# A change to a kernel

A Trainium2 kernel in Tile. Each change is traced through the code before it is run; then its result is given, and at the end why.

## The inputs

From the reference program:

~~~python
D_MODEL = 1024
BATCH = 1
SEQ = 128
DEPTH = 2
DEC_BATCH = 1
DEC_SEQ = 512
PAST_LEN = 128
GRID_W = 64
N_MIXERS = 2
N_POOL_LAYERS = (DEPTH + 1) // 2
N_RET_LAYERS = DEPTH // 2
POOL_WINDOWS = (2, 4, 8, 16)
POOL_GROUPS = 4
POOL_GC = D_MODEL // POOL_GROUPS
RET_HEADS = 4
RET_DK = D_MODEL // RET_HEADS
RET_DV = 2 * RET_DK
RET_HK = RET_HEADS * RET_DK
RET_HV = RET_HEADS * RET_DV
RET_IN = 2 * RET_HK + 2 * RET_HV
RET_CHUNK = 128
D_FF = 4 * D_MODEL
ROPE_BASE = 10000.0
NORM_EPS = 1e-6
GN_EPS = 1e-5
N_MOD = 6
kernel_name = "hybrid_pool_retention_diffusion_step"
_drawn_inputs = setup_inputs
def setup_inputs(seed: int = 0) -> dict:
    key = jax.random.key(seed)
    ks = jax.random.split(key, 20)
    f32 = jnp.float32
    nrm = lambda k, s: jax.random.normal(k, s, f32)
    return {
        "x_prompt": nrm(ks[0], (BATCH, SEQ, D_MODEL)),
        "x_sample": nrm(ks[1], (DEC_BATCH, DEC_SEQ, D_MODEL)),
        "state_ret": 0.5 * nrm(ks[2], (DEC_BATCH, N_RET_LAYERS, 2, RET_HEADS, RET_DK, RET_DV)),
        "c": nrm(ks[3], (DEC_BATCH, D_MODEL)),
        "c_ctx": nrm(ks[4], (D_MODEL,)),
        "w_ada": 0.5 * D_MODEL ** -0.5 * nrm(ks[5], (DEPTH, D_MODEL, N_MOD * D_MODEL)),
        "b_ada": 0.01 * nrm(ks[6], (DEPTH, N_MOD * D_MODEL)),
        "norm_mix_w": 1.0 + 0.05 * nrm(ks[7], (DEPTH, D_MODEL)),
        "norm_mlp_w": 1.0 + 0.05 * nrm(ks[8], (DEPTH, D_MODEL)),
        "pool_w": POOL_GC ** -0.5 * nrm(ks[9], (N_POOL_LAYERS, POOL_GROUPS, POOL_GC, POOL_GC)),
        "pool_b": 0.01 * nrm(ks[10], (N_POOL_LAYERS, POOL_GROUPS, POOL_GC)),
        "pool_scale": 1.0 + 0.1 * nrm(ks[11], (N_POOL_LAYERS, D_MODEL)),
        "ret_w_in": D_MODEL ** -0.5 * nrm(ks[12], (N_RET_LAYERS, D_MODEL, RET_IN)),
        "ret_decay": 5.0 + jnp.arange(RET_HEADS, dtype=f32)[None, None, :]
                     + 0.1 * nrm(ks[13], (N_RET_LAYERS, 2, RET_HEADS)),
        "ret_gn_w": 1.0 + 0.05 * nrm(ks[14], (N_RET_LAYERS, RET_HEADS, RET_DV)),
        "ret_w_out": RET_HV ** -0.5 * nrm(ks[15], (N_RET_LAYERS, RET_HV, D_MODEL)),
        "mlp_w1": D_MODEL ** -0.5 * nrm(ks[16], (DEPTH, D_MODEL, D_FF)),
        "mlp_w2": D_FF ** -0.5 * nrm(ks[17], (DEPTH, D_FF, D_MODEL)),
        "final_norm_w": 1.0 + 0.05 * nrm(ks[18], (D_MODEL,)),
    }
def setup_inputs(seed=0):
    import zlib
    import numpy as np
    out = dict(_drawn_inputs(seed))
    spreads = {}
    factors = {'pool_b': 6.821, 'ret_gn_w': 6.481}
    for name, (base, spread) in spreads.items():
        noise = np.random.default_rng([zlib.crc32(name.encode()), seed]).standard_normal(out[name].shape)
        drawn = base * np.exp(spread * noise) if base else spread * noise
        out[name] = __import__('jax').numpy.asarray(drawn.astype(out[name].dtype))
    for name, factor in factors.items():
        out[name] = (out[name] * factor).astype(out[name].dtype)
    return out
~~~

## The kernel

This version passes the check below. Parts that the changes do not touch are left out, as marked.

~~~python
from contextlib import ExitStack
import numpy as np
import concourse.bass as bass
import concourse.tile as tile
from concourse import mybir
from concourse._compat import with_exitstack
F32 = mybir.dt.float32
F32R = mybir.dt.float32r
I16 = mybir.dt.int16
I32 = mybir.dt.int32
AF = mybir.ActivationFunctionType
ALU = mybir.AluOpType
AX = mybir.AxisListType
PSUM = bass.MemoryType.PSUM
D = 1024
KD = D // 128
SEQ = 128
LAT = 512
GRID_W = 64
ROWS = LAT // GRID_W
DFF = 4096
HEADS = 4
DK = 256
DV = 512
WINDOWS = (2, 4, 8, 16)
NORM_EPS = 1e-6
GN_EPS = 1e-5
TOK = LAT + SEQ
HALF = TOK // 2
HALVES = (slice(0, HALF), slice(HALF, TOK))
PARTS = (((0, slice(0, HALF)),), ((0, slice(0, LAT - HALF)), (1, slice(LAT - HALF, HALF))))
C_ID = 0
C_ROPE = 128
C_N = C_ROPE + 4 * (ROWS + GRID_W)
W_C = 4 * SEQ
W_R = W_C + 4 * GRID_W
SPAN = 2 * ROWS - 2
W_N = W_R + 4 * SPAN
MODES = ("pppp ppvv", "vvgv vgvv", "vvpv vpvg", "vgvg gpvg", "vgpv vpvg")
MODE5 = "s s"
PLAN = ("a2 l a4 w0 a2 w1 v a3 w2 a4 d0 a4 w3 d1 w4 a3 d2 w5 d3 a3 w6 a1 d4 w7 a3 d5 a3 d6 a1 d7",
        "", "a2", "a2", "a2", "a1", "", "", "")
LAG = 1
FIRST = "x x x x x"
LATE = (False, True)
TURN = 5
BACK = 5
OTHER = (0, 4)
AHEAD = 1
FREE = 5
FAST = ((1, 2, 3), (1, 2, 3))
STEPS = (((0, 0, 0, 0, 3, 2, 3, 0), (0, 1, 0, 1, 0, 0, 0, 0)),
         ((), (0, 1, 0, 1, 0, 1, 0, 0)),
         ((), (0, 1, 0, 1, 0, 1, 0, 0)),
         ((), ()))
def constants():
    half, quarter = DK // 2, DK // 4
    freqs = np.float32(10000.0) ** (-np.arange(quarter, dtype=np.float32) / np.float32(quarter))
    freqs = freqs.astype(np.float32)
    tab = np.zeros((128, C_N), np.float32)
    tab[:, C_ID:C_ID + 128] = np.eye(128, dtype=np.float32)
    col = C_ROPE
    for scale in (1.0, DK ** -0.5):
        for n in (ROWS, GRID_W):
            ang = np.arange(n, dtype=np.float32)[None, :] * freqs[:, None]
            c, s = np.cos(ang), np.sin(ang)
            tab[:, col:col + n] = np.concatenate([c, c], 0) * scale
            tab[:, col + n:col + 2 * n] = np.concatenate([-s, s], 0) * scale
            col += 2 * n
    def window(n, w):
        t = np.arange(n)
        lo, hi = np.clip(t - w // 2, 0, n), np.clip(t - w // 2 + w, 0, n)
        return ((t[:, None] >= lo[None, :]) & (t[:, None] < hi[None, :])).astype(np.float32)
    win = np.zeros((128, W_N), np.float32)
    inv = np.zeros((4, TOK), np.float32)
    for g, w in enumerate(WINDOWS):
        p, c, r = window(SEQ, w), window(GRID_W, w), window(ROWS, w)
        win[:, g * SEQ:(g + 1) * SEQ] = p
        win[:, W_C + g * GRID_W:W_C + (g + 1) * GRID_W] = np.concatenate([c, c], 0)
        dist = np.arange(-SPAN // 2 + 1, SPAN // 2 + 1)
        for e in range(2):
            win[64 * e:64 * e + 64, W_R + g * SPAN:W_R + (g + 1) * SPAN] = (
                (e >= dist - w // 2) & (e < dist - w // 2 + w)).astype(np.float32)
        inv[g, :LAT] = (1.0 / (r.sum(0)[:, None] * c.sum(0)[None, :])).reshape(-1)
        inv[g, LAT:] = 1.0 / p.sum(0)
    return tab, win, inv
@with_exitstack
def hybrid_kernel(ctx: ExitStack, tc: tile.TileContext, x_prompt, x_sample, state_ret, c, c_ctx, w_ada, b_ada,
                  norm_mix_w, norm_mlp_w, pool_w, pool_b, pool_scale, ret_w_in, ret_decay, ret_gn_w, ret_w_out,
                  mlp_w1, mlp_w2, final_norm_w, tab, win, inv, y_prompt, y_sample, new_state):
    nc = tc.nc
    V, S, G, T = nc.vector, nc.scalar, nc.gpsimd, nc.tensor
    uid = [0]
    def nm(s):
        uid[0] += 1
        return f"{s}_{uid[0]}"
    const = ctx.enter_context(tc.tile_pool(name="const", bufs=1))
    xp = ctx.enter_context(tc.tile_pool(name="xp", bufs=1))
    hp = ctx.enter_context(tc.tile_pool(name="hp", bufs=1))
    wst = ctx.enter_context(tc.tile_pool(name="wst", bufs=2))
    wsp = ctx.enter_context(tc.tile_pool(name="wsp", bufs=4))
    tmp = ctx.enter_context(tc.tile_pool(name="tmp", bufs=1))
    psum = ctx.enter_context(tc.tile_pool(name="psum", bufs=8, space=PSUM))
    def bank():
        return psum.tile([128, 512], F32, tag="ps", name=nm("ps"))
    def th():
        return t5()[:, 0:HALF]
    def t5():
        return tmp.tile([128, 512], F32, tag="t", name=nm("t"), bufs=7)
    def split(src, hi, lo, sub=V):
        S.copy(hi, src)
        sub.tensor_tensor(lo, src, hi.bitcast(F32), ALU.subtract)
        return hi, lo
    def rsqrt(y, v, t):
        V.tensor_scalar(y.bitcast(I32), v.bitcast(I32), 1, None, ALU.logical_shift_right)
        V.tensor_scalar(y.bitcast(I32), y.bitcast(I32), -1.0, float(0x5f3759df), ALU.mult, ALU.add)
        V.tensor_tensor(t, y, y, ALU.mult)
        V.tensor_tensor(t, t, v, ALU.mult)
        V.scalar_tensor_tensor(t, t, -10.0 / 3.0, t, ALU.add, ALU.mult)
        V.scalar_tensor_tensor(y, t, 5.0, y, ALU.add, ALU.mult)
        V.tensor_tensor(t, y, y, ALU.mult)
        V.scalar_tensor_tensor(t, t, -0.5 * 0.375 ** 3, v, ALU.mult, ALU.mult)
        V.scalar_tensor_tensor(y, t, 1.5 * 0.375, y, ALU.add, ALU.mult)
    extra = []
    def load(src, shape, st=None):
        if not st:
            pool, n = extra[0] if extra else (wst, 2)
            if extra:
                extra.append(extra.pop(0))
            st = pool.tile([128, 2048], F32, tag="wst", name=nm("wst"), bufs=n)
        st = st.rearrange("p (a b) -> p a b", a=shape[0])
        nc.sync.dma_start(out=st, in_=src.rearrange("(k p) n -> p k n", p=128))
        return st
    def split_w(src, sub=V, pool=wsp):
        k, n = src.shape[1:]
        if pool is wsp:
            hi, lo = (pool.tile([128, 1024], F32R, tag=e, name=nm(e), bufs=4) for e in ("whi", "wlo"))
        else:
            both = pool.tile([128, 2048], F32, tag="both", name=nm("both"), bufs=4).bitcast(F32R)
            hi, lo = both[:, 0:1024], both[:, 1024:2048]
        hi, lo = (z.rearrange("p (k n) -> p k n", k=k) for z in (hi, lo))
        return split(src, hi, lo, sub)
    def weights(src, pools=(wsp,), other=0):
        k = src.shape[0] // 128
        wide = 1024 // k
        raw, parts = {}, {}
        def get(j):
            i = j * 128 // wide
            if i not in parts:
                if i // 2 not in raw:
                    raw[i // 2] = load(src[:, i // 2 * 2 * wide:(i // 2 + 1) * 2 * wide], (k, 2 * wide))
                parts[i] = split_w(raw[i // 2][:, :, i % 2 * wide:(i % 2 + 1) * wide], sub=G if i < other else V,
                                   pool=pools[i % len(pools)])
            o = j * 128 % wide
            return [z[:, :, o:o + 128] for z in parts[i]]
        return get
    def mm3(out, w, a, first, last, more=False):
        (wh, wl), (ah, al) = w, a
        T.matmul(out, wh, ah, start=first, stop=False, skip_group_check=more)
        T.matmul(out, wh, al, start=False, stop=False, skip_group_check=more)
        T.matmul(out, wl, ah, start=False, stop=last, skip_group_check=more)
    def gemm(ws, act, h, mid=None):
        out = [bank()[:, 0:HALF] for _ in ws]
        for k in range(len(act)):
            if mid and k == len(act) // 2:
                mid()
            for o, w in zip(out, ws):
                mm3(o, [z[:, k] for z in w], [z[:, HALVES[h]] for z in act[k]], k == 0, k == len(act) - 1)
        return out
    toks = [x_sample[0, 128 * i:128 * i + 128, :] for i in range(4)] + [x_prompt[0]]
    first = tc.tile_pool(name="first", bufs=1)
    fp0 = first.__enter__()
    rc = fp0.tile([16, 128], F32, name="rc")
    nc.scalar.dma_start(out=rc[0:8], in_=c.rearrange("a (n p) -> (a n) p", p=128))
    nc.gpsimd.dma_start(out=rc[8:16], in_=c_ctx.rearrange("(n p) -> n p", p=128))
    tab_sb = const.tile([128, C_N], F32, name="tab_sb")
    nc.scalar.dma_start(out=tab_sb[:, 0:C_ROPE], in_=tab[:, 0:C_ROPE])
    ident = tab_sb[:, C_ID:C_ID + 128]
    ones_d = const.tile([128, 128], F32, name="ones_d")
    V.memset(ones_d, 1.0 / D)
    ones_v = const.tile([128, 128], F32, name="ones_v")
    V.memset(ones_v, 1.0 / DV)
    pc = bank()
    T.transpose(pc[:, 0:16], rc, ident[0:16, 0:16])
    cs = fp0.tile([128, KD, 2], F32, name="cs")
    S.activation(cs, pc[:, 0:16].rearrange("p (c k) -> p k c", c=2), AF.Silu)
    c4 = const.tile([128, KD, 4], F32, name="c4")
    V.memset(c4, 0.0)
    V.tensor_copy(c4[:, :, 0:2], cs)
    chl = const.tile([128, KD, 4], F32R, name="chl")
    V.tensor_copy(chl[:, :, 0:2], cs)
    V.tensor_tensor(chl[:, :, 2:4], cs, chl[:, :, 0:2].bitcast(F32), ALU.subtract)
    vec = const.tile([128, 168], F32, name="vec")
    O_MIX, O_MLP, O_PB, O_PS, O_FN, O_GN, O_B = 0, 16, 32, 40, 48, 56, 72
    def vectors():
        r0 = fp0.tile([72, 128], F32, name="r0")
        r1 = fp0.tile([96, 128], F32, name="r1")
        for o, src in ((O_MIX, norm_mix_w), (O_MLP, norm_mlp_w), (O_PB, pool_b), (O_PS, pool_scale),
                       (O_FN, final_norm_w), (O_GN, ret_gn_w)):
            names = " ".join("abc"[:len(src.shape)])
            flat = src.rearrange(f"{names} -> ({names})") if len(src.shape) > 1 else src
            n = flat.shape[0] // 128
            nc.scalar.dma_start(out=r0[o:o + n, :], in_=flat.rearrange("(n p) -> n p", p=128))
        nc.scalar.dma_start(out=r1, in_=b_ada.rearrange("l (n p) -> (l n) p", p=128))
        pv = bank()
        T.transpose(pv[:, 0:72], r0, ident[0:72, 0:72])
        T.transpose(pv[:, 72:168], r1, ident[0:96, 0:96])
        V.tensor_copy(vec, pv[:, 0:168])
    mod = [[const.tile([128, KD, 2], F32, name=f"mod{i}_{m}") for m in range(6)] for i in range(2)]
    ready = set()
    room = [None, None]
    def ada(works, lag):
        queue, late = [], []
        def products(pa, w, lhs, kk, first, last):
            for k in range(2):
                for j, z in enumerate(w):
                    T.matmul(pa, lhs[:, kk + k, :], z[:, k, :], start=first and k == 0 and j == 0,
                             stop=last and k == 1 and j == len(w) - 1)
            if last:
                row = t5()[0:4]
                S.copy(row, pa)
                return row
        def turn(i, m, q, row):
            pt = bank()
            for k in range(4):
                T.transpose(pt[:, k * 4:k * 4 + 4], row[:, k * 128:(k + 1) * 128], ident[0:4, 0:4])
            V.tensor_reduce(mod[i][m][:, q * 4:q * 4 + 4, :], pt[:, 0:16].rearrange("p (n s c) -> p n c s", s=2, c=2),
                            axis=AX.X, op=ALU.add)
            done(i, m)
        def done(i, m):
            if (i, m) not in half:
                half.add((i, m))
                return
            ob = O_B + i * 48 + m * KD
            bias = vec[:, ob:ob + KD].unsqueeze(2).to_broadcast([128, KD, 2])
            V.tensor_tensor(mod[i][m], mod[i][m], bias, ALU.add)
            ready.add((i, m))
        def sums(acc, w, kk):
            for k in range(2):
                for j in range(2):
                    by = c4[:, kk + k, j:j + 1]
                    if kk + k == 0:
                        V.tensor_scalar(acc[:, j], w[:, k], by, None, ALU.mult)
                    else:
                        V.scalar_tensor_tensor(acc[:, j], w[:, k], by, acc[:, j], ALU.mult, ALU.add)
        def turn_sums(i, m, q, acc):
            for j in range(2):
                pt = bank()
                for k in range(4):
                    T.transpose(pt[:, k * 128:(k + 1) * 128], acc[:, j, k * 128:(k + 1) * 128], ident)
                V.tensor_reduce(mod[i][m][:, q * 4:q * 4 + 4, j], pt.rearrange("p (n k) -> p n k", n=4), axis=AX.X,
                                op=ALU.add)
            done(i, m)
        def issue():
            place, args = queue.pop(0)
            row = products(*args)
            if late:
                turn(*late.pop())
            if row is not None:
                late.append((*place, row))
        def load_all():
            for i, m, _ in works:
                for q in range(2):
                    for p in range(0, 4, 2):
                        col = m * D + q * 512
                        yield load(w_ada[i, p * 256:p * 256 + 512, col:col + 512], (4, 512), room[0] and room[0]())
        half, loads, pieces = set(), [], load_all()
        for i, m, modes in works:
            for q, modes_q in enumerate(modes.split()):
                if modes_q == "s":
                    acc = room[1]()[:, 0:1024].rearrange("p (j n) -> p j n", j=2)
                else:
                    pa = bank()[0:4, :]
                for p in range(4):
# ... lines 275 to 279 left out
                    if modes_q == "s":
                        sums(acc, w, 2 * p)
                        if queue:
                            issue()
# ... lines 284 to 286 left out
                        if p == 3:
                            turn_sums(i, m, q, acc)
                        continue
                    mode = modes_q[p]
# ... lines 291 to 297 left out
        if late:
            turn(*late.pop())
    def ada_sums(works, place):
        for i, m in works:
            for q in range(4):
                col = m * D + q * 256
                w = load(w_ada[i, :, col:col + 256], (8, 256))
                acc = place()
                for k in range(KD):
                    for j in range(2):
                        by = c4[:, k, j:j + 1]
                        if k == 0:
                            V.tensor_scalar(acc[j], w[:, k], by, None, ALU.mult)
                        else:
                            V.scalar_tensor_tensor(acc[j], w[:, k], by, acc[j], ALU.mult, ALU.add)
                yield
                pt = bank()
                for j in range(2):
                    for k in range(2):
                        T.transpose(pt[:, (2 * j + k) * 128:(2 * j + k + 1) * 128], acc[j][:, k * 128:(k + 1) * 128], ident)
                V.tensor_reduce(mod[i][m][:, q * 2:q * 2 + 2, :], pt.rearrange("p (j n k) -> p n j k", j=2, n=2),
                                axis=AX.X, op=ALU.add)
            ob = O_B + i * 48 + m * KD
            V.tensor_tensor(mod[i][m], mod[i][m], vec[:, ob:ob + KD].unsqueeze(2).to_broadcast([128, KD, 2]), ALU.add)
            ready.add((i, m))
    def stepper(gen):
        def step(n=1, until=None):
            while n if until is None else until not in ready:
                try:
                    next(gen)
                except StopIteration:
                    return
                n -= 1
        return step
    def scale_of(i, m, o):
        a = const.tile([128, KD, 2], F32, name=nm("a"))
        V.scalar_tensor_tensor(a, mod[i][m], 1.0, vec[:, o:o + KD].unsqueeze(2).to_broadcast([128, KD, 2]),
                               ALU.add, ALU.mult)
        return a
    xall = xp.tile([128, KD, TOK], F32, name="xall")
    xT = [xall[:, d, :] for d in range(KD)]
    class Squares:
        def __init__(self, ones, eps, late=False):
            self.acc, self.ones, self.n, self.eps = None, ones, 0, eps
            self.late = [] if late else None
            self.v = self.r = None
        def add(self, *ts):
            first = self.n == 0
            sq = tmp.tile([128, HALF], F32, tag="sqacc", name=nm("sqacc"), bufs=2) if first else th()
# ... lines 347 to 355 left out
            elif first:
                self.acc = sq
            elif self.n == 1:
                V.scalar_tensor_tensor(self.acc, sq, self.eps, self.acc, ALU.add, ALU.add)
            else:
                V.tensor_tensor(self.acc, self.acc, sq, ALU.add)
            self.n += 1
        def total(self, left):
            while len(self.late) > left:
                start = self.v is None
                if start:
                    self.v = bank()[:, 0:HALF]
                T.matmul(self.v, self.ones, self.late.pop(0), start=start, stop=left == 0 and not self.late)
        def rstd(self):
# ... lines 370 to 373 left out
            else:
                self.v = bank()[:, 0:HALF]
                T.matmul(self.v, self.ones, self.acc, start=True, stop=True)
            t = th()
            y = tmp.tile([128, HALF], F32, tag="rstd", name=nm("rstd"), bufs=2)
# ... lines 379 to 381 left out
    def h_tiles(d, dt=F32R):
        return [hp.tile([128, TOK], dt, tag=f"h{d}{e}", name=nm(f"h{d}{e}")) for e in "hl"]
    def norm_tile(h, d, r, a, sh, tiles):
        t = th()
        hi, lo = (z[:, HALVES[h]] for z in tiles[d])
        if len(PARTS[h]) > 1:
            f = th()
            V.tensor_tensor(t, xT[d][:, HALVES[h]], r, ALU.mult)
            for j, cols in PARTS[h]:
                S.activation(f[:, cols], t[:, cols], AF.Identity, scale=a[:, d, j:j + 1], bias=sh[:, d, j:j + 1])
            S.copy(hi, f)
            return lambda: V.tensor_tensor(lo, f, hi.bitcast(F32), ALU.subtract)
        for j, cols in PARTS[h]:
            V.scalar_tensor_tensor(t[:, cols], xT[d][:, HALVES[h]][:, cols], a[:, d, j:j + 1], r[:, cols],
                                   ALU.mult, ALU.mult)
            S.activation(hi[:, cols], t[:, cols], AF.Identity, bias=sh[:, d, j:j + 1])
        def low():
            for j, cols in PARTS[h]:
                V.scalar_tensor_tensor(lo[:, cols], t[:, cols], sh[:, d, j:j + 1], hi[:, cols].bitcast(F32),
                                       ALU.add, ALU.subtract)
        return low
    def add_to_x(d, h, ps, gate):
        for j, cols in PARTS[h]:
            x = xT[d][:, HALVES[h]][:, cols]
            V.scalar_tensor_tensor(x, ps[:, cols], gate[:, d, j:j + 1], x, ALU.mult, ALU.add)
    def tail(product, gate, along):
        sqs = [Squares(ones_d, NORM_EPS * D / 128) for _ in range(2)]
        for h in range(2):
            for n in range(KD):
                ps = product(n, h)
                if h == 1:
                    along(n, sqs[0])
                add_to_x(n, h, ps, gate)
                sqs[h].add(xT[n][:, HALVES[h]])
        along(KD, sqs[0])
        return sqs[1]
    def normed(norm):
        r, splits = [], []
        def along(n, sq):
            if n == 0:
                r.append(sq.rstd())
                return
            splits.append(norm(0, n - 1, r[0]))
            for part in splits[:-1] if n < KD else splits:
                part()
            del splits[:-1]
        return along
    def follow(sq, norm, items):
        r = []
        def products(item, h, mid=None):
            return gemm([w() for w in item[0]], item[1], h, mid)
        out = products(items[0], 0, lambda: r.append(sq.rstd()))
        splits = []
        for d in range(KD):
            splits.append(norm(1, d, r[0]))
            if d:
                splits[d - 1]()
        splits[-1]()
        items[0][2](0, out)
        for h in range(2):
            for item in items[1 - h:]:
                item[2](h, products(item, h))
    with tc.tile_pool(name="pool", bufs=1) as pp:
        extra[:] = [(wst, 2), (pp, 3), (pp, 3), (wst, 2), (pp, 3)]
        win_sb = pp.tile([128, W_N], F32, name="win_sb")
        room[1] = lambda: pp.tile([128, 1024], F32, tag="acc", name=nm("acc"), bufs=1)
        astep = stepper(ada([(0, m, modes) for m, modes in zip((1, 0, 2, 4, 3), MODES)], LAG))
        ss = pp.tile([128, 8], F32, name="ss")
        rs = pp.tile([128, 8], F32, name="rs")
        r2 = pp.tile([128, 8], F32, name="r2")
        xt = []
        for word in FIRST.split():
            if word[0] == "a":
                astep(int(word[1:]))
            else:
                i = len(xt)
                xt.append(pp.tile([128, D], F32, name=f"xt{i}"))
                nc.sync.dma_start(out=xt[i], in_=toks[i])
        for i in range(5):
            junk = wsp.tile([128, D], F32R, tag="whi", name=nm("junk"))
            S.activation(junk, xt[i], AF.Square, accum_out=ss[:, i:i + 1])
        def turned(i, copy):
            for b in range(2):
                ps = bank()
                for d in range(4):
                    o = (b * 4 + d) * 128
                    T.transpose(ps[:, d * 128:(d + 1) * 128], xt[i][:, o:o + 128], ident)
                copy(xall[:, b * 4:b * 4 + 4, i * 128:i * 128 + 128], ps.rearrange("p (d t) -> p d t", d=4))
# ... lines 470 to 481 left out
        def group(g):
            iv = pp.tile([128, TOK], F32, tag="iv", name=nm("iv"), bufs=2)
            nc.scalar.dma_start(out=iv, in_=inv[g:g + 1, :].to_broadcast([128, TOK]))
            pm = pp.tile([128, SPAN, GRID_W], F32R, tag="pm", name=nm("pm"), bufs=2)
            r = win_sb[:, W_R + g * SPAN:W_R + (g + 1) * SPAN]
            cw = win_sb[:, W_C + g * GRID_W:W_C + (g + 1) * GRID_W]
            G.tensor_tensor(pm, r.unsqueeze(2).to_broadcast([128, SPAN, GRID_W]),
                            cw.unsqueeze(1).to_broadcast([128, SPAN, GRID_W]), ALU.mult)
            xh, xl = ([t5().rearrange("p (i n) -> p i n", i=2).bitcast(F32R) for _ in range(2)] for _ in range(2))
            for i in range(4):
                split(xt[i][:, g * 256:(g + 1) * 256], xh[i // 2][:, i % 2], xl[i // 2][:, i % 2])
            return iv, pm, xh, xl
# ... lines 494 to 520 left out
        def scaled_diff(d):
            if not a0:
                astep(until=(0, 0))
                a0.append(scale_of(0, 1, O_MIX))
            t = pp.tile([128, TOK], F32, tag="df", name=nm("df"), bufs=2)
# ... lines 526 to 536 left out
        def load_tables():
            nc.sync.dma_start(out=win_sb, in_=win)
            nc.sync.dma_start(out=tab_sb[:, C_ROPE:], in_=tab[:, C_ROPE:])
        def run(plan):
            for word in plan.split():
                {"w": pooled, "d": scaled_diff, "a": astep, "v": vectors, "l": load_tables}[word[0]](*map(int, word[1:]))
        run(PLAN[0])
        astep(until=(0, 2))
        ga = pp.tile([128, KD, 2], F32, name="ga0")
        gb = pp.tile([128, KD, 2], F32, name="gb0")
# ... lines 547 to 553 left out
        pst = wst.tile([128, 2048], F32, tag="wst", name=nm("wst")).rearrange("p (g k n) -> p g k n", g=4, k=2)
        nc.sync.dma_start(out=pst, in_=pool_w[0].rearrange("g (k p) n -> p g k n", p=128))
        for g in range(0, 4, 2):
            hi, lo = (wsp.tile([128, 1024], F32R, tag=e, name=nm(e)).rearrange("p (g k n) -> p g k n", g=2, k=2)
# ... lines 558 to 560 left out
        def pool_get(n):
            return [z[:, n // 2 % 2, :, n % 2 * 128:n % 2 * 128 + 128] for z in pw[n // 4]]
        h0 = []
        def pool_add(n, h):
            add_to_x(n, h, gemm([pool_get(n)], diff[n // 2 * 2:n // 2 * 2 + 2], h)[0], ga)
        sqs = [Squares(ones_d, NORM_EPS * D / 128, late) for late in LATE]
        for h in range(2):
# ... lines 568 to 575 left out
            sqs[h].add(xT[KD - 1][:, HALVES[h]])
        astep(until=(0, 3))
        h0 = [scale_of(0, 4, O_MLP), mod[0][3], [h_tiles(d) for d in range(KD)]]
        norm0 = lambda h, d, r: norm_tile(h, d, r, *h0)
        splits = [norm0(0, 0, r0)]
        for d in range(1, KD):
# ... lines 582 to 588 left out
    def decays():
        dec = th()[:, 0:8]
        y, s, s2, lg, ll, nlg = (const.tile([128, 8], F32, name=f"lg{k}") for k in range(6))
# ... lines 592 to 609 left out
        zeta = const.tile([128, 8], F32, name="zeta")
        npos = const.tile([128, 896], I16, name="npos")
        G.iota(npos, [[1, 896]], base=-384, channel_multiplier=-1)
        ipos = const.tile([128, 2, 512], I16, name="ipos")
        G.iota(ipos[:, 0, :], [[1, 512]], base=1, channel_multiplier=0)
        G.iota(ipos[:, 1, :], [[-1, 512]], base=512, channel_multiplier=0)
        ppos = const.tile([128, 2], F32, name="ppos")
# ... lines 617 to 624 left out
    def mlp(i, sq, norm, hm, step, along):
        with tc.tile_pool(name=f"hid{i}", bufs=1) as hid:
            room[:] = [None, lambda: hid.tile([128, 2048], F32, tag="both", name=nm("both"), bufs=4)]
            blocks = [slice(b * 1024, (b + 1) * 1024) for b in range(4)]
            gets = []
            for cols in blocks:
                gets.append(weights(mlp_w1[i, :, cols], other=OTHER[i] if cols is blocks[0] else 0))
                gets.append(weights(mlp_w2[i, cols], (wsp, hid) if cols is blocks[3] else (wsp,)))
            def get(b, n):
                for o in range(1, AHEAD + 1):
                    if b * 8 + n + o < 64 and not ((b * 8 + n + o) // 16 in FAST[i] and (b * 8 + n + o) // 8 % 2 == 0):
                        gets[(b * 8 + n + o) // 8]((n + o) % 8)
                return gets[b](n)
            def quarters():
                both = [hid.tile([128, 2048], F32, tag="both", name=nm("tq"), bufs=4).bitcast(F32R) for _ in range(4)]
                place = lambda q, t: [both[q][:, (2 * t + e) * HALF:(2 * t + e + 1) * HALF] for e in range(2)]
                part = lambda d, h: [z[:, HALVES[h]] for z in hm[d]]
                for q in range(4):
                    b11, b12, b21, b22 = (th() for _ in range(4))
# ... lines 644 to 657 left out
            def seven(src):
                (a11, a12), (a21, a22) = ([st[:, 4 * e:4 * e + 4] for e in range(2)] for st in (
                    load(src[:, o:o + 256], (8, 256)) for o in (0, 256)))
                def parts():
                    return [wsp.tile([128, 1024], dt, tag=e, name=nm(e), bufs=4).rearrange("p (k n) -> p k n", k=4)
                            for e, dt in (("whi", F32R), ("wlo", F32R))]
# ... lines 664 to 709 left out
            for b in range(4):
                act = [[hid.tile([128, TOK], F32R, tag=f"a{n}{e}", name=nm("a")) for e in "hl"] for n in range(8)]
                def hidden(n, h, ps):
                    r, f = th(), th()
                    S.activation(r, ps, AF.Relu)
                    S.activation(f, r, AF.Square)
                    split(f, *[z[:, HALVES[h]] for z in act[n]])
                def pair(n):
                    def take(h, out):
                        for j, ps in enumerate(out):
                            hidden(n + j, h, ps)
                    return [lambda j=j: get(0, n + j) for j in range(2)], hm, take
                if b == 0:
                    follow(sq, norm, [pair(0), pair(2)])
# ... lines 724 to 739 left out
                if i == 0 and b == 0:
                    step(until=(0, 5))
                if b == 3:
                    room[:] = [None, None]
                    return tail(lambda n, h: gemm([get(7, n)], act, h)[0], mod[i][5], along)
                for n in range(KD):
                    for h in range(2):
                        add_to_x(n, h, gemm([get(2 * b + 1, n)], act, h)[0], mod[i][5])
                    step(STEPS[b][1][n])
    def modulations():
        yield from ada([(0, 5, MODE5)], 0)
        yield from ada_sums([(1, 1), (1, 0)], lambda: [tmp.tile([128, HALF], F32, tag="sqacc", name=nm("acc"),
                                                                bufs=2)[:, 0:256] for _ in range(2)])
    step0 = stepper(modulations())
    h1 = []
    def norm1(h, d, r):
        if not h1:
            step0(until=(1, 0))
            h1.extend([scale_of(1, 1, O_MIX + KD), mod[1][0], [h_tiles(d) for d in range(KD)]])
        return norm_tile(h, d, r, *h1)
    sq = mlp(0, sq, norm0, h0[2], step0, normed(norm1))
    h1t = h1[2]
    with tc.tile_pool(name="ret", bufs=1) as rp:
        def r5():
            return rp.tile([128, 512], F32R, tag="r5", name=nm("r5"), bufs=6)
        lg, nlg, npos, ipos, zeta = tables
        def slots(n, width):
            return [rp.tile([128, TOK], F32R, tag=f"A{n + e}", name=nm("A"))[:, 0:width] for e in range(2)]
        def queries_keys(hd):
            rot, prm = {}, {}
            gets = {}
            for nmq, c0 in (("q", hd * DK), ("k", 1024 + hd * DK)):
                gets[nmq] = weights(ret_w_in[0, :, c0:c0 + 256])
                for t in range(2):
                    parts = slots(4 * (nmq == "k") + 2 * t, LAT)
                    t1 = rp.tile([128, LAT], F32, tag=f"q{t}", name=nm("q")) if nmq == "q" else None
                    prm[nmq, t] = rp.tile([128, SEQ], F32, tag=f"p{nmq}{t}", name=nm("pr"))
                    rot[nmq, t] = (t1, parts)
            def take(nmq, t, h, ps):
                ct = C_ROPE if nmq == "q" else C_ROPE + 144
                t1, parts = rot[nmq, t]
                n = (HALF, LAT - HALF)[h]
                cols = slice(HALF * h, HALF * h + n)
                sw = th()[:, 0:n]
                t1 = th()[:, 0:n] if t1 is None else t1[:, cols]
                S.copy(sw[0:64], ps[64:128, 0:n])
                S.copy(sw[64:128], ps[0:64, 0:n])
                if h == 1:
                    S.activation(prm[nmq, t], ps[:, n:HALF], AF.Copy, scale=1.0 if nmq == "q" else DK ** -0.5)
                rw = slice(HALF // GRID_W * h, HALF // GRID_W * h + n // GRID_W)
                shape = [128, n // GRID_W, GRID_W]
                if t == 0:
                    cb, sb = (tab_sb[:, ct + o:ct + o + 8][:, rw].unsqueeze(2).to_broadcast(shape) for o in (0, 8))
                else:
                    cb, sb = (tab_sb[:, ct + o:ct + o + 64].unsqueeze(1).to_broadcast(shape) for o in (16, 80))
                grid = lambda z: z.rearrange("p (r q) -> p r q", q=GRID_W)
                V.tensor_tensor(grid(t1), grid(ps[:, 0:n]), cb, ALU.mult)
                V.tensor_tensor(grid(sw), grid(sw), sb, ALU.mult)
                V.tensor_tensor(t1, t1, sw, ALU.add)
                split(t1, *[z[:, cols] for z in parts])
            def pair(nmq):
                def take2(h, out):
                    for t, ps in enumerate(out):
                        take(nmq, t, h, ps)
                return [lambda t=t: gets[nmq](t) for t in range(2)], h1t, take2
            def single(nmq, t):
                for h in range(2):
                    take(nmq, t, h, gemm([gets[nmq](t)], h1t, h)[0])
            return (rot, prm), [pair("q"), pair("k")], [(lambda u=u: single(*u)) for u in
                                                         ((nmq, t) for nmq in "qk" for t in range(2))]
        def mean_of(src):
            m = rp.tile([128, 1], F32, tag="cm", name=nm("cm"), bufs=4)
            V.tensor_reduce(m, src, axis=AX.X, op=ALU.add)
            V.tensor_scalar(m, m, -1.0 / DV, None, ALU.mult)
            return m
        def centre(src, hi, lo):
            m = mean_of(src)
            S.activation(hi, src, AF.Identity, bias=m)
            V.scalar_tensor_tensor(lo, src, m, hi.bitcast(F32), ALU.add, ALU.subtract)
            return hi, lo
        def values(hd):
            out = [bank() for _ in range(5)]
            c0 = 2048 + hd * DV
            for e in range(2):
                st = load(ret_w_in[0, e * 512:(e + 1) * 512, c0:c0 + 512], (4, 512))
                for f in range(2):
                    w = split_w(st[:, 2 * f:2 * f + 2])
                    for i in range(5):
                        for k in range(2):
                            hh = [z[:, i * 128:i * 128 + 128] for z in h1t[e * 4 + f * 2 + k]]
                            first, last = e == 0 and f == 0 and k == 0, e == 1 and f == 1 and k == 1
                            T.matmul(out[i], hh[0], w[0][:, k, :], start=first, stop=False)
                            T.matmul(out[i], hh[1], w[0][:, k, :], start=False, stop=False)
                            T.matmul(out[i], hh[0], w[1][:, k, :], start=False, stop=last)
            vs = [centre(out[i], *[rp.tile([128, DV], F32R, tag=f"v{i}{e}", name=nm("v")) for e in "hl"])
                  for i in range(4)]
            vpr = t5()
            vpc = rp.tile([128, DV], F32, tag="vpc", name=nm("vpc"))
            S.copy(vpr, out[4])
            V.tensor_scalar(vpc, vpr, mean_of(vpr), None, ALU.add)
            return vs, split(vpr, t5().bitcast(F32R), t5().bitcast(F32R)), vpc
        def states(hd, prm, vpr):
            pk = bank()
            for t in range(2):
                T.transpose(pk[:, t * 128:(t + 1) * 128], prm["k", t], ident)
            kz = []
            for rr in range(2):
                both = t5().bitcast(F32R)
                hi, lo = both[:, 0:256], both[:, 256:512]
                z = zeta[:, 4 * rr + hd:4 * rr + hd + 1]
                S.activation(hi, pk[:, 0:256], AF.Copy, scale=z)
                V.scalar_tensor_tensor(lo, pk[:, 0:256], z, hi.bitcast(F32), ALU.mult, ALU.subtract)
                kz.append((hi, lo))
            yield
            for rr in range(2):
                for t in range(2):
                    pst = bank()
                    mm3(pst, [z[:, t * 128:(t + 1) * 128] for z in kz[rr]], vpr, True, True)
                    so = t5()
                    S.copy(so, pst)
                    nc.gpsimd.dma_start(out=new_state[0, 0, rr, hd, t * 128:(t + 1) * 128, :], in_=so)
                yield
        def gates(hd):
            get = weights(ret_w_in[0, :, 4096 + hd * DV:4096 + (hd + 1) * DV])
            def one(e, mid=None, between=None):
                sg = rp.tile([128, TOK], F32, tag=f"sg{e}", name=nm("sg"))
                for h in range(2):
                    S.activation(sg[:, HALVES[h]], gemm([get(e)], h1t, h, mid if h == 0 else None)[0], AF.Silu)
                    if between:
                        next(between, None)
                return sg
            return one
        def attention(hd, rot, prm, vs, vpc):
            lf, lb, nlb = lg[:, hd:hd + 1], lg[:, 4 + hd:5 + hd], nlg[:, 4 + hd:5 + hd]
            xi = [rp.tile([128, TOK], F32, tag=f"sg{3 - r}", name=nm("xi"))[:, 0:LAT] for r in range(2)]
            for r in range(2):
                S.activation(xi[r], ipos[:, r, :], AF.Exp, scale=(lf, lb)[r])
            dm = rp.tile([128, 896], F32, tag="dm", name=nm("dm"))
            V.tensor_scalar(dm, npos, 0.0, lf, ALU.max, ALU.mult)
            for cols in (slice(0, 448), slice(448, 896)):
                t = t5()[:, 0:448]
                V.tensor_scalar(t, npos[:, cols], 0.0, nlb, ALU.min, ALU.mult)
                V.tensor_tensor(dm[:, cols], dm[:, cols], t, ALU.add)
            S.activation(dm, dm, AF.Exp)
            def state_operands(r, t):
                st = t5()
                nc.sync.dma_start(out=st, in_=state_ret[0, 0, r, hd, t * 128:(t + 1) * 128, :])
                sh_, sl_ = centre(st, r5(), r5())
                qx = t5()
                V.tensor_tensor(qx, rot["q", t][0], xi[r], ALU.mult)
                return sh_, sl_, split(qx, r5(), r5())
            first = state_operands(0, 0)
            return lambda: attend(hd, rot, prm, vs, vpc, dm, state_operands, first)
        def attend(hd, rot, prm, vs, vpc, dm, state_operands, first):
            osl = [bank() for _ in range(4)]
            def from_state(r, t):
                sh_, sl_, q = first if r == t == 0 else state_operands(r, t)
                for e in range(4):
                    cols = slice(e * 128, (e + 1) * 128)
                    mm3(osl[e], (sh_[:, cols], sl_[:, cols]), q, r == t == 0, r == t == 1)
            for t in range(2):
                from_state(0, t)
            def scores(jt):
                sp = bank()
                for t in range(2):
                    kh, kl = (z[:, jt * 128:jt * 128 + 128] for z in rot["k", t][1])
                    mm3(sp, (kh, kl), rot["q", t][1], t == 0, t == 1)
                sc_ = t5()
                V.tensor_tensor(sc_, sp, dm[:, 384 - 128 * jt:896 - 128 * jt], ALU.mult)
                return split(sc_, r5(), r5())
            def outputs(jt, sc_):
                for e in range(4):
                    cols = slice(e * 128, (e + 1) * 128)
                    mm3(osl[e], (vs[jt][0][:, cols], vs[jt][1][:, cols]), sc_, False, False)
            ready = [scores(0)]
            for jt in range(1, 4):
                ready.append(scores(jt))
                outputs(jt - 1, ready[jt - 1])
            outputs(3, ready[3])
            for t in range(2):
                from_state(1, t)
            pp_ = bank()
            for t in range(2):
                T.matmul(pp_[:, 0:128], prm["k", t], prm["q", t], start=(t == 0), stop=(t == 1))
            scp = rp.tile([128, 128], F32, tag="scp", name=nm("scp"))
            V.tensor_tensor(scp, pp_[:, 0:128], dm[:, 384:512], ALU.mult)
            po = bank()
            for e in range(4):
                T.matmul(po[:, e * 128:(e + 1) * 128], vpc[:, e * 128:(e + 1) * 128], scp, start=True, stop=True)
            return osl, po
        def gated(hd, gate, sg, osl, po):
            sqs = [Squares(ones_v, GN_EPS * DV / 128), Squares(ones_v, GN_EPS * DV / 128)]
            pe = [po[:, e * 128:(e + 1) * 128] for e in range(4)]
            for e in range(4):
                sqs[0].add(osl[e][:, 0:HALF])
                sqs[1].add(osl[e][:, HALF:LAT], pe[e])
            r = []
            sg.append(gate(2, lambda: r.extend([sq.rstd() for sq in sqs])))
            us = [slots(2 * e, TOK) for e in range(4)]
            for e in range(4):
                if e == 2:
                    sg.append(gate(3))
                w = vec[:, O_GN + hd * 4 + e:O_GN + hd * 4 + e + 1]
                V.scalar_tensor_tensor(sg[e][:, 0:LAT], osl[e], w, sg[e][:, 0:LAT], ALU.mult, ALU.mult)
                V.scalar_tensor_tensor(sg[e][:, LAT:TOK], pe[e], w, sg[e][:, LAT:TOK], ALU.mult, ALU.mult)
                for h in range(2):
                    u = th()
                    V.tensor_tensor(u, sg[e][:, HALVES[h]], r[h], ALU.mult)
                    split(u, *[z[:, HALVES[h]] for z in us[e]])
            return us
        qk, pairs, _ = queries_keys(0)
        follow(sq, norm1, pairs)
        vv = values(0)
        h2 = []
        def norm2(h, d, r):
            if not h2:
                h2.extend([scale_of(1, 4, O_MLP + KD), mod[1][3], [h_tiles(d) for d in range(KD)]])
            return norm_tile(h, d, r, *h2)
        step1 = stepper(ada_sums([(1, 2), (1, 4), (1, 3), (1, 5)], lambda: [rp.tile(
            [128, 256], F32, tag=f"acc{j}", name=nm("acc")) for j in range(2)]))
        for hd in range(HEADS):
            gate = gates(hd)
            final = states(hd, qk[1], vv[1])
            next(final)
            attn = attention(hd, *qk, vv[0], vv[2])
            step1()
            sg = [gate(0, between=final)]
            step1()
            sg.append(gate(1, between=final))
            step1()
            us = gated(hd, gate, sg, *attn())
            step1()
            get = weights(ret_w_out[0, hd * DV:(hd + 1) * DV])
            if hd < HEADS - 1:
                vv = values(hd + 1)
                if hd == 0:
                    step1(until=(1, 2))
                for n in range(KD):
                    for h in range(2):
                        add_to_x(n, h, gemm([get(n)], us, h)[0], mod[1][2])
                qk, _, singles = queries_keys(hd + 1)
                for u in singles:
                    u()
            else:
                sq = tail(lambda n, h: gemm([get(n)], us, h)[0], mod[1][2], normed(norm2))
    def finish():
        wb = [hp.tile([128, TOK], F32, tag=f"h0{e}", name=nm("wb"))[:, 0:512] for e in "hl"]
        for b in range(2):
            nc.sync.dma_start(out=wb[b], in_=final_norm_w[b * 512:(b + 1) * 512].unsqueeze(0).to_broadcast([128, 512]))
        starts = ((0, 128, 192), (320, 384, 512))
        outs = ((y_sample[0, 0:128], y_sample[0, 128:256], y_sample[0, 256:320]),
                (y_sample[0, 320:448], y_sample[0, 448:512], y_prompt[0]))
        r = {}
        def rstd(h, sq):
            v = bank()[:, 0:3]
            for j, o in enumerate(starts[h]):
                T.matmul(v[:, j:j + 1], sq.acc[:, o - h * HALF:o - h * HALF + 128], ones_d[:, 0:1], start=True, stop=True)
            y, t = (const.tile([128, 3], F32, name=nm("r")) for _ in range(2))
            rsqrt(y, v, t)
            r[h] = y
        def out(h, j):
            o = starts[h][j]
            for b in range(2):
                ps = bank()
                for d in range(4):
                    T.transpose(ps[:, d * 128:(d + 1) * 128], xT[b * 4 + d][:, o:o + 128], ident)
                y = hp.tile([128, TOK], F32, tag=f"h{1 + 3 * h + j}{'hl'[b]}", name=nm("y"))[:, 0:512]
                V.scalar_tensor_tensor(y, ps, r[h][:, j:j + 1], wb[b], ALU.mult, ALU.mult)
                rows = outs[h][j]
                (nc.sync, nc.scalar)[b].dma_start(out=rows[:, b * 512:(b + 1) * 512], in_=y[128 - rows.shape[0]:128])
        return rstd, out
    final = []
    def along(n, sq):
        if n == 0:
            final.extend(finish())
            final[0](0, sq)
        elif n % 2 == 0 and n < KD:
            final[1](0, n // 2 - 1)
    sq = mlp(1, sq, norm2, h2[2], lambda n=1, until=None: None, along)
    final[0](1, sq)
    for j in range(3):
        final[1](1, j)
_INS = ['x_prompt', 'x_sample', 'state_ret', 'c', 'c_ctx', 'w_ada', 'b_ada', 'norm_mix_w', 'norm_mlp_w', 'pool_w',
        'pool_b', 'pool_scale', 'ret_w_in', 'ret_decay', 'ret_gn_w', 'ret_w_out', 'mlp_w1', 'mlp_w2', 'final_norm_w']
_OUTS = [((1, SEQ, D), 'float32'), ((1, LAT, D), 'float32'), ((1, 1, 2, HEADS, DK, DV), 'float32')]
def kernel(**inputs):
    import concourse.bacc as _bacc
    from concourse.bass_utils import run_bass_kernel_spmd as _run
    nc = _bacc.Bacc("TRN2", target_bir_lowering=False, num_devices=1)
    arrays, args = {}, []
    tab, win, inv = constants()
    given = [(name, inputs[name]) for name in _INS] + [("tab", tab), ("win", win), ("inv", inv)]
    for name, a in given:
        a = np.ascontiguousarray(a)
        arrays[f"in_{name}_dram"] = a
        args.append(nc.dram_tensor(f"in_{name}_dram", a.shape, mybir.dt.from_np(a.dtype), kind="ExternalInput").ap())
    for i, (shape, dtype) in enumerate(_OUTS):
        dt = mybir.dt.from_np(np.dtype(dtype))
        args.append(nc.dram_tensor(f"out_{i}_dram", shape, dt, kind="ExternalOutput").ap())
    with tile.TileContext(nc) as tc:
        hybrid_kernel(tc, *args)
    r = _run(nc, [arrays], core_ids=[0])
    return tuple(r.results[0][f"out_{i}_dram"] for i in range(len(_OUTS)))
~~~

## The check

Each version is built for the chip and then run in the instruction-level simulator with its race detector on. The run must end, and the outputs must be finite and agree with the reference within bounds. A version can fail by a data race, a semaphore race, a deadlock, NaN or inf, wrong values, a read of memory that it has not written, or a refusal by the build. The simulator fills memory that was never written with NaN and refuses most reads of bytes that still belong to an earlier tile. Tile gives a tile its slot at its first write; tiles of one tag take their slots in the order in which the code first writes them, while other ready work may be reordered; a deadlock over slots is found when the kernel is built.

## Change 1, to the kernel above

~~~diff
--- before.py
+++ after.py
@@ -45,7 +45,7 @@
 LATE = (False, True)
 TURN = 5
 BACK = 5
-OTHER = (0, 4)
+OTHER = (0, 0)
 AHEAD = 1
 FREE = 5
 FAST = ((1, 2, 3), (1, 2, 3))
@@ -964,7 +964,8 @@
             attn = attention(hd, *qk, vv[0], vv[2])
             step1()
             sg = [gate(0, between=final)]
-            step1()
+            if hd == 0:
+                step1()
             sg.append(gate(1, between=final))
             step1()
             us = gated(hd, gate, sg, *attn())
@@ -974,6 +975,8 @@
                 vv = values(hd + 1)
                 if hd == 0:
                     step1(until=(1, 2))
+                else:
+                    step1()
                 for n in range(KD):
                     for h in range(2):
                         add_to_x(n, h, gemm([get(n)], us, h)[0], mod[1][2])
~~~

### Trace

1. The hunks.
- Hunk 1: `OTHER = (0, 4)` becomes `(0, 0)`. It feeds `other=OTHER[i]` in `weights` for block 0 of `mlp_w1[1]`, hence the `sub` engine of `split_w`; tags `whi`, `wlo`, `wst`.
- Hunk 2: the `step1()` between `gate(0)` and `gate(1)` runs only for `hd == 0`.
- Hunk 3: for `hd` 1 and 2 one `step1()` is added after `values(hd + 1)`. Both touch `ada_sums`: tags `acc0`, `acc1`, `wst`, `ps`, and `mod[1][2,4,3,5]`.

2. Hunk 1. `sub=G if i < other else V` now always gives V. The instruction is `sub.tensor_tensor(lo, src, hi.bitcast(F32), ALU.subtract)`. Both inputs are SBUF tiles starting at partition 0, so they share a quadrant, and the operands are legal for VectorE. The write order of `wlo` is unchanged, and Tile emits the wait on `S.copy(hi, src)`.

3. The generator. `ada_sums` has one `yield` per (work, q), 16 in all. Call 1 sums piece (1,2) q0. Each later call transposes and reduces the previous piece into `mod`, then loads and sums the next. After the fourth reduce of a work come the bias add and `ready.add`. So (1,2) is finished at call 5, (1,4) at call 9, (1,3) at call 13, and (1,5) at call 17, which is the call that raises `StopIteration` after running that code.

4. Count in the passing version. hd 0: four calls (1 to 4), then `step1(until=(1, 2))` loops `while until not in ready`: call 5 adds (1,2) and yields, total 5. hd 1: 6 to 9. hd 2: 10 to 13. hd 3: 14 to 17. Exactly 17, with nothing to spare.

5. Count after the change. hd 0: unchanged, 5. hd 1: three calls before `get` (6, 7, 8), then `hd < HEADS - 1` holds and the `else` gives call 9. hd 2: 10, 11, 12, then 13. hd 3: the call after `attention` (14), the call after `gate(1)` (15), the call after `gated` (16). The second call is skipped because `hd != 0`. The added call sits inside `if hd < HEADS - 1:`, and hd 3 takes the outer `else` with `sq = tail(...)`. Total 16.

6. Is `norm2` served? It reads `mod[1][4]` through `scale_of(1, 4, O_MLP + KD)` and `mod[1][3]`, first inside `tail` at hd 3. They are complete at calls 9 and 13, both traced by the end of hd 2. `mod[1][2]` is complete at call 5, before the first `add_to_x`.

7. What has `mod[1][5]` received after 16 calls? Call 13 finishes (1,3) and sums (1,5) q0. Call 14 reduces q0 into `mod[1][5][:, 0:2, :]`, call 15 reduces q1 into `[:, 2:4, :]`, call 16 reduces q2 into `[:, 4:6, :]` and sums q3 into `acc`, then yields. The line `V.tensor_reduce(mod[i][m][:, q * 2:q * 2 + 2, :], ...)` for q = 3 belongs to call 17, as does the bias add. Neither is traced, so `[:, 6:8, :]` has no writer.

8. Does any later call resume the generator? `step1` appears only in the head loop. The last layer is `mlp(1, sq, norm2, h2[2], lambda n=1, until=None: None, along)`: its `step` does nothing, so `step(STEPS[b][1][n])` cannot reach `ada_sums`. Lines 644 to 709 and 724 to 739 of `mlp` are left out; `mlp` receives only that stub. The tile is made by `const.tile([128, KD, 2], F32, name=f"mod{i}_{m}")` with no memset.

9. The read. In `mlp(1)`, b = 0: `add_to_x(n, h, gemm(...)[0], mod[i][5])` reads `gate[:, d, j:j + 1]` as pointer scalar. d = 0 to 5 reads written values that lack the bias, which is finite and wrong but shows only at the final comparison. d = 6, h = 0 reads `mod[1][5][:, 6, 0:1]`, bytes 48 to 51 of the 64-byte row, never written. `const` is opened first with `bufs=1`, so these bytes hold the NaN fill and no earlier tile. The NaN would pass into `xT[6]` and `xT[7]`, then through `Squares` into both `y` outputs.

10. The moved call, hd 1 and 2. `acc0` and `acc1` have one slot each; their transposes are traced before the next `place()`. `values` has five banks whose readers (`centre`, `S.copy(vpr, out[4])`) are already traced, so `pt = bank()` waits only on earlier work. The `wst` load precedes the first `get(n)`, which loads lazily. This is the position that hd 0 uses for call 5, and no slot cycle arises, since every release depends on instructions traced earlier. The last `acc` pair is written and never read, and its release depends on its writers alone.

11. Weighing. Hunk 1 and the moved call close. The lost 17th call is certain on every schedule: rows 6 and 7 of `mod[1][5]` are read without a writer, and the bias is missing from rows 0 to 5. The unwritten read in `add_to_x` is met first, NaN in `xT` follows from it, and the wrong values rank last. The forecast is failure by a read of unwritten memory, with a NaN report as the close alternative.

Verdict before the run: it reads memory that it has not written, or goes out of bounds (chance of passing: 2 in 100).

### Result

The version read memory that it had not written, or went out of bounds.

~~~text
RuntimeError: Attempt to read data for sbuf tensor mod1_5_110 (id: 25) accessed memory that's uninitialized
~~~

## Trying a fix

Steps 5, 7 and 9 found this fault: the message's `mod1_5_110` is `mod[1][5]`, whose last eighth-pair columns lack call 17. The new `if hd == 0:` drops the call at `hd` 3, which has no replacement; restoring it there supplies the reduce and the bias add.

~~~diff
--- before.py
+++ after.py
@@ -965,5 +965,5 @@
             step1()
             sg = [gate(0, between=final)]
-            if hd == 0:
+            if hd in (0, HEADS - 1):
                 step1()
             sg.append(gate(1, between=final))
~~~

The calls now number 5, 4, 4 and 4, which makes 17, so the last reduce and the bias add of `mod[1][5]` are traced before `mlp(1, ...)`. At `hd` 3 the four calls stand where the passing version has them, so no new slot order arises there. What remains is the moved call at `hd` 1 and 2 and the VectorE subtract from `OTHER`, which the first fault may have hidden; both looked legal in the trace. Chance of passing: 93 in 100.

The patched version passed the check.

The run confirms that call 17 was what `mod[1][5]` lacked; the patched version was not run on a chip. The patch cures the fault and gives up only the skip at `hd` 3. A `step1()` before `sq = tail(...)` is another place (not run). "last eighth-pair columns" is wrong: call 17 reduces into `[:, 6:8, :]`, the last quarter. The `OTHER` hunk and the moved calls passed together, and no run tested either alone.

## Why change 1 failed

The rule comes from the code: each piece of `ada_sums` is reduced only on the resume after its `yield`, and the bias add follows the fourth reduce. Sixteen yields therefore need one more call than there are yields. Before the change, five calls at `hd` 0 and four at each later head protected the read. A chip would be harmed too (not run): the code leaves two rows of the gate unwritten and the bias missing.

The trace in hindsight. Steps 5 and 7 decided it, and both hold. Step 8 gives the left-out range too widely, since the six lines from `def seven(src):` inside it are printed; the slip does not bear on the fault. The step noted left-out lines of `mlp` and rested on the stub `step`; the message confirms that bytes of the tile still had no writer when they were read. The result settles the doubt in step 11: the simulator refuses the read itself, before NaN can spread into `xT`. Step 10 held too, since neither the failing nor the patched version was refused for a slot deadlock. The missing bias on rows 0 to 5 is also mended in the patched version, whose call 17 adds it.

To carry over. When calls that advance a generator are moved or put under a condition in a loop, recount them for every trip, including a last trip that takes another branch. Compare the total with the number of yields plus one when the final writes come after the last `yield`.
